# A change to a kernel

A Trainium2 kernel in Tile. Each change is traced through the code before it is run; then its result is given, and at the end why.

## The inputs

From the reference program:

~~~python
D_MODEL = 1024
BATCH = 1
SEQ = 1024
DEPTH = 2
CTX_LEN = 256
GRID_W = 64
N_MIXERS = 4
MLP_HIDDEN = 4 * D_MODEL
N_MOD = 6
NORM_EPS = 1e-6
NEG_INF = -1e30
ATTN_HEADS = 16
ATTN_KV_HEADS = 4
ATTN_GROUP = ATTN_HEADS // ATTN_KV_HEADS
HEAD_DIM = D_MODEL // ATTN_HEADS
WINDOW = 128
ATTN_BLOCK = 128
ROPE_BASE = 10000.0
ROPE_AXIS_DIM = HEAD_DIM // 2
ROPE_FREQS = ROPE_AXIS_DIM // 2
GLA_HEADS = 4
GLA_KEY_DIM = D_MODEL // 2
GLA_VAL_DIM = D_MODEL
GLA_DK = GLA_KEY_DIM // GLA_HEADS
GLA_DV = GLA_VAL_DIM // GLA_HEADS
GLA_GATE_RANK = 16
GLA_TAU = 16.0
SCAN_CHUNK = 64
RWKV_HEAD_SIZE = 64
RWKV_HEADS = D_MODEL // RWKV_HEAD_SIZE
RWKV_DECAY_RANK = 64
RWKV_AAA_RANK = 64
RWKV_GATE_RANK = 128
RWKV_LN_EPS = 64e-5
L2_EPS = 1e-12
HGRN_EXPAND = 128
HGRN_HEADS = D_MODEL // HGRN_EXPAND
HGRN_FORGET_DIM = HGRN_HEADS * HGRN_EXPAND
HGRN_IN_DIM = D_MODEL // HGRN_HEADS
N_ATTN_LAYERS = (DEPTH + 3) // N_MIXERS
N_GLA_LAYERS = (DEPTH + 2) // N_MIXERS
~~~

The reference program's inputs, by name, type and shape:

~~~text
x: float32 [1, 1024, 1024]
c: float32 [1, 1024]
ctx: float32 [1, 256, 1024]
c_ctx: float32 [1024]
w_mod: float32 [2, 1024, 6144]
b_mod: float32 [2, 6144]
g_pre_mix: float32 [2, 1024]
g_post_mix: float32 [2, 1024]
g_pre_mlp: float32 [2, 1024]
g_post_mlp: float32 [2, 1024]
w_mlp_in: float32 [2, 1024, 4096]
w_mlp_out: float32 [2, 4096, 1024]
attn_w_qkv: float32 [1, 1024, 1536]
attn_w_o: float32 [1, 1024, 1024]
attn_sink: float32 [1, 16]
gla_w_in: float32 [1, 1024, 3072]
gla_w_gate_down: float32 [1, 2, 1024, 16]
gla_w_gate_up: float32 [1, 2, 16, 512]
gla_gate_bias: float32 [1, 2, 512]
gla_g_norm: float32 [1, 256]
gla_w_o: float32 [1, 1024, 1024]
rwkv_mix: float32 [0, 6, 1024]
rwkv_w_rkv: float32 [0, 3, 1024, 1024]
rwkv_w0: float32 [0, 2, 1024]
rwkv_w_down: float32 [0, 2, 1024, 64]
rwkv_w_up: float32 [0, 2, 64, 1024]
rwkv_a0: float32 [0, 2, 1024]
rwkv_a_down: float32 [0, 2, 1024, 64]
rwkv_a_up: float32 [0, 2, 64, 1024]
rwkv_g_down: float32 [0, 1024, 128]
rwkv_g_up: float32 [0, 128, 1024]
rwkv_k_k: float32 [0, 1024]
rwkv_k_a: float32 [0, 1024]
rwkv_r_k: float32 [0, 16, 64]
rwkv_ln_w: float32 [0, 1024]
rwkv_ln_b: float32 [0, 1024]
rwkv_w_o: float32 [0, 1024, 1024]
hgrn_w_in: float32 [0, 1024, 3072]
hgrn_w_f: float32 [0, 2, 1024, 1024]
hgrn_lb: float32 [2, 1024]
hgrn_g_norm: float32 [0, 128]
hgrn_w_o: float32 [0, 1024, 1024]
~~~

## The kernel

This version passes the check below. Parts that the changes do not touch are left out, as marked.

~~~python
import heapq
import math
from contextlib import ExitStack
import numpy as np
import concourse.bass as bass
import concourse.tile as tile
from concourse import mybir
from concourse.masks import make_identity
F32 = mybir.dt.float32
F32R = mybir.dt.float32r
AF = mybir.ActivationFunctionType
ALU = mybir.AluOpType
PSUM = bass.MemoryType.PSUM
DRAM = bass.MemoryType.DRAM
P = 128
D = 1024
KT = D // P
SEQ = 1024
CTX = 256
NC_T = CTX // P
NL_T = SEQ // P
NT = NC_T + NL_T
HID = 4096
HEADS = 16
KVH = 4
HD = 64
GRID_W = 64
EPS = 1e-6
# ... lines 29 to 31 left out
DV = 256
# ... lines 33 to 39 left out
        self.kb, self.groups = kb, groups
        self.at = {i: (g, n) for g, grp in enumerate(groups) for n, i in enumerate(grp)}
        self.slots = [None] * len(groups)
# ... lines 43 to 50 left out
    def pieces(self, i):
        g, n = self.at[i]
        sl = self.alloc(g)
        per = KT // len(sl[0])
        ts = slice(P * n, P * (n + 1))
        return [(per * j, per * (j + 1), sl[0][j][:, :, ts], sl[1][j][:, :, ts]) for j in range(len(sl[0]))]
    def group(self, g, k):
        sl = self.slots[g]
        per = KT // len(sl[0])
        return tuple(sl[part][k // per][:, k % per, :] for part in range(2))
    def tile(self, i, k):
        g, n = self.at[i]
        return tuple(a[:, P * n : P * (n + 1)] for a in self.group(g, k))
# ... lines 64 to 66 left out
    def at(self, t, f):
        heapq.heappush(self.items, (max(t, self.now), self.n, f))
        self.n += 1
# ... lines 70 to 74 left out
class MlpIn:
    def __init__(self, kb, l, halves, ctx):
        self.kb, self.l, self.halves, self.ctx = kb, l, halves, ctx
        self.at = {i: (h, n) for h, tiles in enumerate(halves) for n, i in enumerate(tiles)}
        self.raw, self.ops = {}, {}
# ... lines 80 to 89 left out
        ts = slice(P * n, P * (n + 1))
        kb.modulated(xn, self.l, 1, kb.stream(i), put=lambda k: self.quarter(h, k // 4)[k % 4 // 2][:, k % 2, ts])
# ... lines 92 to 100 left out
        kb, raw = self.kb, self.raw
# ... lines 102 to 107 left out
    def apart(self, j, c):
        src = self.raw[{1: (0, 0), 2: (0, 1), 3: (0, 1), 4: (1, 1), 5: (0, 0), 6: "M", 7: (1, 0)}[j]][c]
        hi, lo = (self.kb.u((P, 2, 512), F32R, f"o{j}{p}") for p in "hl")
        self.kb.split(src, hi, lo)
        self.ops.setdefault(j, []).extend((hi[:, k, :], lo[:, k, :]) for k in range(2))
class Weights:
    def __init__(self, one):
        self.one, self.got = one, []
    def load(self, n=1):
        for _ in range(min(n, KT - len(self.got))):
            self.got.append(self.one(len(self.got)))
    def __getitem__(self, k):
        self.load(k + 1 - len(self.got))
        return self.got[k]
class Backbone:
# ... lines 123 to 128 stand in the diff
        self.hp = es.enter_context(tc.tile_pool(name="hp", bufs=6))
        self.pp = es.enter_context(tc.tile_pool(name="pp", bufs=1, space=PSUM))
        self.dp = es.enter_context(tc.tile_pool(name="dp", bufs=1, space=DRAM))
    def nm(self, s):
        self.n += 1
        return f"{s}_{self.n}"
    def u(self, shape=(P, 1024), dt=F32, s="u"):
        free = int(np.prod(shape[1:]))
        tl = self.up.tile([P, 1024], dt, tag="u", name=self.nm(s))
        if len(shape) == 4:
            return tl[:, :free].rearrange("p (a b c) -> p a b c", a=shape[1], b=shape[2])
        if len(shape) == 3:
            return tl[:, :free].rearrange("p (a b) -> p a b", a=shape[1])
        return tl[:, :free]
    def half(self, s="h", dt=F32):
        return self.hp.tile([P, 512], dt, tag="half", name=self.nm(s))
    def small(self, w, s="sm"):
        return self.sm.tile([P, w], F32, tag=f"s{w}", name=self.nm(s), bufs=12 if w == 2 else 6)
    def const(self, shape, s, dt=F32, tag=None):
# ... lines 148 to 153 stand in the diff
        self.nc.scalar.copy(hi, src)
        self.nc.vector.tensor_tensor(lo, src, hi.bitcast(F32), op=ALU.subtract)
    def weight(self, srcs, s="w"):
        raw = self.u(s=s + "r")
        for sl, ap in srcs:
            dst = raw[sl] if not callable(sl) else sl(raw)
            self.nc.sync.dma_start(dst, ap)
        hi, lo = self.u(dt=F32R, s=s + "h"), self.u(dt=F32R, s=s + "l")
        self.split(raw, hi, lo)
        return hi, lo
    def sums(self, c, out, a, b, op):
        (self.nc.gpsimd if c else self.nc.vector).tensor_tensor(out, a, b, op=op)
    def mm3(self, out, a, b, start, stop, onto=False):
        mm = self.nc.tensor.matmul
        mm(out, a[0], b[0], start=start, stop=False, skip_group_check=onto)
        mm(out, a[0], b[1], start=False, stop=False, skip_group_check=onto)
        mm(out, a[1], b[0], start=False, stop=stop, skip_group_check=onto)
    def rms(self, x, junk):
        ss = self.small(1, "ss")
        self.nc.scalar.activation(junk, x, AF.Square, accum_out=ss)
        return self.rstd(ss, 1, 1.0 / D)
# ... lines 175 to 191 left out
        rows = self.half("rows")[:40, :P]
# ... lines 193 to 217 left out
    def mod_sums(self, vectors):
        nc, t = self.nc, self.t
        units = [(l, j, k) for l, j in vectors for k in range(KT)]
        def load(n):
            l, j, k = units[n]
            raw = self.u(s="wm")
            nc.sync.dma_start(raw, t["w_mod"][l, P * k : P * (k + 1), D * j : D * (j + 1)])
            return raw
        raw = load(0)
        for n, (l, j, k) in enumerate(units):
            streams = range(2 if l == 0 or j < 2 else 1)
            if k == 0:
                acc = [self.u(s="ma") for _ in streams]
# ... lines 231 to 239 left out
            if k == KT - 1:
                self.mod_gate(l, j // 3, acc) if j % 3 == 2 else self.mod_columns(l, j, acc)
        yield
    def mod_columns(self, l, j, acc):
        nc = self.nc
        which = j // 3
        out = self.const([P, 2, KT], f"{'SG'[j % 3]}{l}{which}")
# ... lines 247 to 253 stand in the diff
                nc.vector.tensor_reduce(
                    out=col[:, 4 * q : 4 * (q + 1)], in_=pt.rearrange("p (c k) -> p c k", c=4), op=ALU.add,
                    axis=mybir.AxisListType.X,
                )
            nc.vector.tensor_tensor(col, col, self.bcol[:, l, KT * j : KT * (j + 1)], op=ALU.add)
            if j % 3 == 1:
                c0 = 16 * which + 8 * l
                nc.vector.scalar_tensor_tensor(col, col, 1.0, self.cols[:, c0 : c0 + KT], ALU.add, ALU.mult)
        self.pre.setdefault((l, which), [None, None])[1 - j % 3] = out
    def mod_gate(self, l, which, acc):
        nc, t = self.nc, self.t
# ... lines 265 to 271 stand in the diff
                cs = slice(512 * h, 512 * (h + 1))
                nc.sync.dma_start(bias[r : r + 32, :], t["b_mod"][l, c0 : c0 + D][cs].partition_broadcast(32))
                nc.sync.dma_start(gain[r : r + 32, :], t[key][l, cs].partition_broadcast(32))
                nc.tensor.matmul(
                    ps[r : r + 32, :], self.ones, acc[s % len(acc)][:, cs], start=True, stop=True, tile_position=(0, r)
                )
        gm = self.const([P, 512], f"gm{which}")
        nc.vector.tensor_tensor(gm, ps, bias, op=ALU.add)
        nc.vector.tensor_tensor(gm, gm, gain, op=ALU.mult)
        self.gm[l, which] = gm
    def mod_first(self):
        nc = self.nc
        G, S = (self.const([P, 2, KT], f"{n}00") for n in "GS")
# ... lines 285 to 288 left out
        def load(c):
            wm = [self.u((P, KT, P), s="wm") for _ in range(2)]
            for j in range(2):
                nc.sync.dma_start(wm[j], w[:, :, D * j + P * c : D * j + P * (c + 1)])
            return wm
        def step(c, wm):
            ps = self.ps1("mod")
# ... lines 296 to 305 left out
        def turn(c, m):
# ... lines 307 to 314 left out
            nc.vector.scalar_tensor_tensor(
                S[:, :, c], pc[:, 32:34], self.bcol[:, 0, c : c + 1], even[:, 0:2], ALU.add, ALU.add
            )
        return load, step, turn
    def gate_rows(self, l, which, s):
        nc = self.nc
        gm = self.gm[l, which]
# ... lines 322 to 328 stand in the diff
    def normed(self, x, junk=None):
        nc = self.nc
        xn = self.u(s="xn") if junk is None else x
        if junk is not None:
            x3 = x.rearrange("p (a b) -> p a b", a=junk.shape[1])
        r = self.rms(x, xn) if junk is None else self.rms(x3, junk)
        nc.vector.tensor_scalar(xn, x, r, None, ALU.mult)
        return xn
# ... lines 337 to 344 stand in the diff
            h = None if put else self.half("h").rearrange("p (k t) -> p k t", k=4)
            for k in range(4):
                kk = 4 * q + k
                to = put(kk) if put else h[:, k, :]
                src = pt[:, P * k : P * (k + 1)]
                sc, sh = G[:, s, kk : kk + 1], S[:, s, kk : kk + 1]
# ... lines 351 to 362 left out
        nc.vector.tensor_tensor(o, y, grow, op=ALU.mult)
# ... lines 364 to 368 left out
        src = t["ctx"][0, P * i : P * (i + 1), :] if i < NC_T else t["x"][0, P * (i - NC_T) : P * (i - NC_T + 1), :]
# ... lines 370 to 401 left out
        a, wq = h.tile(i, k), self.wq[k]
# ... lines 403 to 406 left out
    def first_tiles(self, xs, h, pre):
        nc = self.nc
        load, step, turn = self.mod_first()
        self.wq, self.wkv = [], []
        wm = [load(0)]
        xT = [self.u((P, 4, 2 * P), s="xT") for _ in range(2)]
        junk = h.alloc(0)[0][0]
        xn = [self.normed(xs.pop(0), junk) for _ in range(2)]
# ... lines 415 to 423 left out
        G, S = self.pre[0, 0]
# ... lines 425 to 469 left out
        st = {}
# ... lines 471 to 501 left out
        st = {}
        halves = (slice(0, 64), slice(64, 128))
# ... lines 504 to 522 left out
        def half(ap, i):
            v = ap.rearrange("p (g two f) -> p g two f", two=2, f=16)[:, :, i, :]
            return v.rearrange("p (h a) f -> p h a f", a=2)
# ... lines 526 to 530 left out
        x1, x2 = half(x, 0), half(x, 1)
        t3 = self.half("t3")[:, :w]
        nc.gpsimd.tensor_tensor(tmp(t3), x1, tab(1), op=ALU.mult)
        t1, t2 = self.half("t1")[:, :w], self.half("t2")[:, :w]
        nc.vector.tensor_tensor(tmp(t1), x1, tab(0), op=ALU.mult)
        nc.vector.tensor_tensor(tmp(t2), x2, tab(1), op=ALU.mult)
        nc.gpsimd.tensor_tensor(x2, x2, tab(0), op=ALU.mult)
        nc.vector.tensor_tensor(x1, tmp(t1), tmp(t2), op=ALU.subtract)
        nc.gpsimd.tensor_tensor(x2, x2, tmp(t3), op=ALU.add)
    def block(self, i):
        if i < NC_T:
            return 0, 0, CTX, self.mask[:, 384:640], list(range(NC_T))
        b = i - NC_T
        k0, k1 = max(b - 1, 0), min(b + 2, NL_T)
        nloc = P * (k1 - k0)
        if b == NL_T - 1:
            mask = self.mask.rearrange("p (a k) -> p a k", a=2)[:, :, 0:256]
        else:
            mask = self.mask[:, 384 - nloc : 640]
        return k0, k1, nloc + CTX, mask, [NC_T + k for k in range(k0, k1)] + list(range(NC_T))
    def scores(self, i, p, i4, qs):
        nc = self.nc
        k0, k1, w, mask, _ = self.block(i)
        off = 768 - w
        ps = [self.ps2("sc") for _ in range(2)]
# ... lines 556 to 568 left out
        nm, sums, den = self.small(2, "nm"), self.small(2, "sum"), self.small(2, "den")
        probs = []
        st = {"probs": probs, "nm": nm, "sums": sums, "den": den, "c0": c0}
# ... lines 572 to 582 left out
        nc.gpsimd.tensor_tensor(den, den, sums, op=ALU.add)
# ... lines 584 to 597 left out
        dst = self.u((P, 2, 512), s="pT")
        res = {}
        for c, part in enumerate(parts):
# ... lines 601 to 634 left out
        pairs = [(i, p, i4) for i in range(NT) for p in range(2) for i4 in range(4)]
# ... lines 636 to 672 left out
    def out_proj(self, o, wo, between):
        py = self.ps2("y")
        for k in range(KT):
            for n in range(2):
                sl = slice(512 * n, 512 * (n + 1))
                self.mm3(py[:, sl], (o[0][:, k, :], o[1][:, k, :]), (wo[k][0][:, sl], wo[k][1][:, sl]), k == 0, k == KT - 1)
            if k == KT // 2 - 1:
                between()
        return py
# ... lines 682 to 694 stand in the diff
        st = [{} for _ in range(n)]
        order = [(m, j) for j in (1, 2, 6, 7) for m in range(g)]
        for m in range(g):
            order += [(m, 5), (m, 4), (m, 3)] if m < g - 1 else [(m, 5), (g, 2), (m, 4), (g, 1), (m, 3)]
        for m in range(g, n):
            order += [(m, 6), (m, 5), (m, 7), (m + 1, 2), (m, 3), (m + 1, 1), (m, 4)]
        order = [(m, j) for m, j in order if m < n]
        if x.ctx:
# ... lines 703 to 709 left out
            order = full
        def load(m):
            s = st[m]
            s["r"] = [self.u((P, KT, P), s="wi") for _ in range(2)]
            for a, r in enumerate(s["r"]):
                c0 = P * (2 * m + a)
                nc.sync.dma_start(r, w_in[:, c0 : c0 + P].rearrange("(k p) n -> p k n", p=P))
            s["b"] = {11: s["r"][0][:, 0:4, :], 21: s["r"][0][:, 4:8, :], 12: s["r"][1][:, 0:4, :], 22: s["r"][1][:, 4:8, :]}
        def apart(m, j):
            s = st[m]
            src = s["M"] if j in (4, 6) else s["b"][{1: 11, 2: 21, 8: 12, 7: 12, 5: 11, 3: 22}[j]]
            op = self.u((P, 2, 4, P), F32R, f"wi{j}")
            self.split(src, op[:, 0], op[:, 1])
            s[j] = [(op[:, 0, k, :], op[:, 1, k, :]) for k in range(4)]
        def sums(m, j):
            s = st[m]
            b = s["b"]
            if j == 2:
                s["M"] = self.half("M").rearrange("p (k n) -> p k n", k=4)
            m2 = s.get("M")
            out, p, q, op = {
                3: (b[12], b[22], b[12], ALU.subtract),
                2: (m2, b[12], b[11], ALU.add),
                1: (b[11], b[22], m2, ALU.subtract),
                4: (m2, b[21], m2, ALU.subtract),
# ... lines 735 to 746 stand in the diff
                ph = self.half_bank("px")[:, :CTX]
                ops = s[1] + s[2] if j == "x0" else s[8] + s[3]
                for k in range(KT):
                    self.mm3(ph, ops[k], x.ctx.group(0, k), k == 0, k == KT - 1)
                s[j] = ph
                return
            bank = {5: "pc", 3: "pc", 2: "pb"}.get(j, "pa")
# ... lines 754 to 757 left out
            onto = j in (6, 7, 4, 3)
            for k in range(4):
                self.mm3(s[bank], s[j][k], x.ops[j][k], k == 0 and not onto, k == 3, onto)
        def after(m, j):
# ... lines 762 to 768 left out
            done = s.setdefault("done", set())
# ... lines 770 to 773 left out
            for need, part, bank, a, half in ((1, 2, "pb", 0, 0), (6, 3, "pc", 1, 0), (7, 5, "pc", 1, 1)):
                if j in (need, part) and {need, part} <= done:
                    t = s["s", need]
                    nc.vector.tensor_tensor(t, s[bank], t, op=ALU.add)
                    nc.scalar.activation(t, t, AF.Relu)
                    out(m, a, half, t)
            if j == 4:
                t = self.half("s4")
# ... lines 782 to 790 stand in the diff
            at[o] = t
            t += 2.56
        for m, j in order:
            tl.at(at[m, j], lambda m=m, j=j: step(m, j))
            tl.at(at[m, j] + 2.56, lambda m=m, j=j: after(m, j))
            if j in ("x0", "x1"):
                tl.at(at[m, j] + 7, lambda m=m, j=j: put_x(m, int(j[1])))
        lead = 5.2
        for m in range(n):
            when = {j: at[m, j] - lead for j in range(1, 8)}
# ... lines 801 to 813 left out
        for c in range(2):
            tl.at(at[0, 2] - 6, lambda c=c: x.apart(2, c))
            tl.at(at[0, 6] - 2, lambda c=c: x.apart(6, c))
            tl.at(at[0, 7] - 3, lambda c=c: x.apart(7, c))
            tl.at(at[0, 5] - 4, lambda c=c: x.apart(5, c))
            tl.at(at[0, 4] - 4, lambda c=c: x.apart(4, c))
            tl.at(at[0, 3] - 4, lambda c=c: x.apart(3, c))
# ... lines 821 to 1024 stand in the diff
        self.reset, self.zc = tail[:, :512].bitcast(F32), tail[:, 512:]
        nc.gpsimd.memset(self.reset, 1.0)
        nc.gpsimd.memset(self.reset.rearrange("p (c t) -> p c t", t=P)[:, :, 0:1], 0.0)
        ones = self.half("ones")[:, :P]
        nc.gpsimd.memset(ones, 1.0)
        tri = self.half("tri")[:, :P]
# ... lines 1031 to 1033 left out
        self.after = self.const([P, P], "after", mybir.dt.int32)
# ... lines 1035 to 1045 left out
    def gla_col_load(self, c0, q):
        raw = self.u((P, 2, 512), s="wgr")
        src = self.t["gla_w_in"][0][256 * q : 256 * (q + 1), c0 : c0 + 512]
        self.nc.sync.dma_start(raw, src.rearrange("(a p) n -> p a n", p=P))
        return raw
    def gla_col_apart(self, raw):
        hi, lo = (self.u((P, 2, 512), F32R, "wg" + x) for x in "hl")
        self.split(raw, hi, lo)
        return [(hi[:, a, :], lo[:, a, :]) for a in range(2)]
    def gla_head_weights(self, c0):
        src = self.t["gla_w_in"][0][:, c0 : c0 + P].rearrange("(k p) n -> p k n", p=P)
        hi, lo = self.weight([(lambda r: r.rearrange("p (k n) -> p k n", k=KT), src)], "wh")
# ... lines 1058 to 1063 left out
    def gla_v(self, h, i, w, hp):
        if (hp, i // 2) not in self.gv:
            self.gv[hp, i // 2] = self.u((P, 2, 512), s="gv")
        self.nc.scalar.copy(self.gv[hp, i // 2][:, i % 2, :], self.rows_proj(h, i, w))
    def gla_og(self, h, i, w, n):
        nc = self.nc
        og, px = self.half("og"), self.rows_proj(h, i, w)
        nc.scalar.activation(og, px, AF.Exp, scale=-1.0)
        nc.scalar.activation(og, og, AF.Ln, bias=1.0)
        nc.scalar.activation(og, og, AF.Exp, scale=-1.0)
        nc.vector.tensor_tensor(og, og, px, op=ALU.mult)
# ... lines 1075 to 1079 left out
        raw = self.u((P, KT, P), s="gd")
# ... lines 1081 to 1087 left out
        raw = self.u((P, 2, 512), s="gu")
# ... lines 1089 to 1216 left out
        pt = self.ps1("kT")
# ... lines 1218 to 1244 left out
        order = list(reversed(range(NC_T))) + list(reversed(range(NC_T, NT)))
# ... lines 1246 to 1304 left out
        on = self.u(s="on")
        ss = self.small(4, "ss4")
        for hd in range(GH):
# ... lines 1308 to 1311 left out
        for hd in range(GH):
# ... lines 1313 to 1317 left out
        hi, lo = self.u((P, KT, P), F32R, "oh"), self.u((P, KT, P), F32R, "ol")
# ... lines 1319 to 1326 left out
    def stream(self, i):
        return 1 if i < NC_T else 0
    def run(self):
# ... lines 1330 to 1332 left out
        groups = [[0, 1], [2, 3, 4, 5], [6, 7, 8, 9]]
# ... lines 1334 to 1375 left out
        rows = ready["rows"]
        later = self.const([P, 768], "later", tag="rope")
        self.gnorm, self.junk = later[:, :DV], later[:, DV:].bitcast(mybir.dt.bfloat16)
# ... lines 1379 to 1389 left out
            def onward(s):
                h.take(xn.pop(s), tiles[s])
                if tiles[s] == h.halves[0][-1]:
                    for c in range(2):
                        h.apart(1, c)
# ... lines 1395 to 1411 left out
        first = {}
        pairs = [(i, i + 4) for i in groups[1]]
        tl = Timeline()
        store = self.hidden_store(True)
        t1 = self.mlp_hidden(tl, 0, h1, store, 2)
# ... lines 1417 to 1423 left out
        more = self.mod_sums([(0, 5)] + [(1, j) for j in range(6)])
        def gla_first(s):
            first.setdefault("rows", {})[s] = self.gate_rows(0, 1, s)
        tl.at(1, rest[0])
        tl.at(10, rest[1])
        for n in range(56):
# ... lines 1430 to 1480 stand in the diff
            return self.gla_head_weights(P * 4 + P * head), self.gla_head_weights(P * head)
        def heads_ready(n, hp):
            if n == 4:
                ready["w"] = weights(2 * hp)
# ... lines 1485 to 1511 left out
        wv = self.gla_col_weights(1536)
# ... lines 1513 to 1519 left out
        on = {}
# ... lines 1521 to 1525 left out
        row = self.gate_rows(1, 0, 0)
        x3d = [self.dp.tile([P, D], F32, name=f"x3d{i}") for i in range(NL_T)]
        h3 = MlpIn(self, 1, groups[1:], None)
        tl = Timeline()
        store = self.hidden_store(False)
        t1 = self.mlp_hidden(tl, 0, h3, store, 3)
# ... lines 1532 to 1542 left out
        last, ends = {"x": {}}, {}
        tl.at(1, rest[0])
        tl.at(7, rest[1])
        def last_rows():
            last["row"] = self.gate_rows(1, 1, 0)
# ... lines 1548 to 1589 stand in the diff
        Backbone(es, tc, t, out).run()
def rope_tables():
    f = np.arange(16, dtype=np.float32)
    inv = np.float32(10000.0) ** (-f * np.float32(2.0) / np.float32(32.0))
    pos = np.arange(SEQ)
    row, col = (pos // GRID_W).astype(np.float32), (pos % GRID_W).astype(np.float32)
# ... lines 1596 to 1618 left out
~~~

## The check

Each version is built for the chip and then run in the instruction-level simulator with its race detector on. The run must end, and the outputs must be finite and agree with the reference within bounds. A version can fail by a data race, a semaphore race, a deadlock, NaN or inf, wrong values, a read of memory that it has not written, or a refusal by the build. The simulator fills memory that was never written with NaN and refuses most reads of bytes that still belong to an earlier tile. Tile gives a tile its slot at its first write; tiles of one tag take their slots in the order in which the code first writes them, while other ready work may be reordered; a deadlock over slots is found when the kernel is built. The race detector takes semaphore waits and drains, with what follows from them, as order. Queue order serves between TensorE's matmuls and transposes, except in the row-tile case below; on another engine it does not order a compute instruction's write after an earlier compute instruction's read, whatever the distance. It also counts as data races, when nothing orders them, two engines on one PSUM bank and 32-partition quadrant, reads included; two matmuls from different row tiles of one tiling mode into one bank and quadrant; and two Pool instructions in which different Q7 cores both read or both write the same 16 partitions, the cores being counted from each operand's start partition. A wait on an engine's compute instruction covers its earlier compute instructions. Most reads of SBUF or PSUM bytes last written under another tensor's name are refused, padding included.

## Change 1, to the kernel above

~~~diff
--- before.py
+++ after.py
@@ -123,6 +123,7 @@
     def __init__(self, es, tc, t, out):
         self.tc, self.nc, self.t, self.out = tc, tc.nc, t, out
         self.n = 0
+        self.tight = False
         self.cp = es.enter_context(tc.tile_pool(name="cp", bufs=1))
         self.sm = es.enter_context(tc.tile_pool(name="sm", bufs=4))
         self.up = es.enter_context(tc.tile_pool(name="up", bufs=SLOTS))
@@ -148,6 +149,8 @@
         return self.cp.tile(list(shape), dt, tag=tag or s, name=s)
     def ps2(self, s="s"):
         return self.pp.tile([P, 1024], F32, tag="s", name=self.nm(s), bufs=2)
+    def bank(self, s):
+        return self.half_bank(s) if self.tight else self.ps1(s)
     def ps1(self, s="b"):
         return self.pp.tile([P, 512], F32, tag="b", name=self.nm(s), bufs=4)
     def split(self, src, hi, lo):
@@ -247,7 +250,7 @@
         for s, a in enumerate(acc):
             col = out[:, s, :]
             for q in range(2):
-                pt = self.ps1("modT")
+                pt = self.bank("modT")
                 for c in range(4):
                     kk = 4 * q + c
                     nc.tensor.transpose(pt[:, P * c : P * (c + 1)], a[:, P * kk : P * (kk + 1)], self.ident)
@@ -265,7 +268,7 @@
         bias, gain = self.half("brow"), self.half("gp")
         c0 = D * (3 * which + 2)
         key = ("g_post_mix", "g_post_mlp")[which]
-        ps = self.ps1("mod")
+        ps = self.bank("mod")
         for s in range(2):
             for h in range(2):
                 r = 32 * (2 * s + h)
@@ -322,7 +325,7 @@
         row = self.u(s="grow")
         for j in range(2):
             r = 32 * (2 * s + j)
-            pb = self.ps1("grow")
+            pb = self.bank("grow")
             nc.tensor.matmul(pb, self.ident[:, r : r + 1].to_broadcast([P, P]), gm, start=True, stop=True)
             nc.scalar.copy(row[:, 512 * j : 512 * (j + 1)], pb)
         return row
@@ -337,8 +340,9 @@
     def modulated(self, xn, l, which, s, dst=(), put=None):
         nc = self.nc
         G, S = self.pre[l, which]
+        both = self.ps2("xt") if self.tight else None
         for q in range(2):
-            pt = self.ps1("xt")
+            pt = both[:, 512 * q : 512 * (q + 1)] if self.tight else self.ps1("xt")
             for k in range(4):
                 kk = 4 * q + k
                 nc.tensor.transpose(pt[:, P * k : P * (k + 1)], xn[:, P * kk : P * (kk + 1)], self.ident)
@@ -682,13 +686,13 @@
     def half_bank(self, s):
         return self.ps2(s)[:, :512]
     def hidden_store(self, ctx):
-        return [
-            (
-                self.dp.tile([P, 4, 2, P], F32, name=self.nm("hd")),
-                self.dp.tile([P, 2, P], F32, name=self.nm("hc")) if ctx else None,
-            )
-            for _ in range(HID // P)
-        ]
+        lat = [self.dp.tile([P, 2, 512], F32, name=self.nm("hd")) for _ in range(HID // P)]
+        if not ctx:
+            return lat, None
+        return lat, {
+            (r, a, kh): self.dp.tile([P, 8, P], F32, name=self.nm("hc"))
+            for r in range(2) for a in range(2) for kh in range(2)
+        }
     def mlp_hidden(self, tl, t0, x, store, g):
         nc, w_in = self.nc, self.t["w_mlp_in"][x.l]
         n = HID // P // 2
@@ -735,12 +739,12 @@
             }[j]
             nc.gpsimd.tensor_tensor(out, p, q, op=op)
         def squared(t, dst):
-            nc.gpsimd.tensor_tensor(dst, t, t, op=ALU.mult)
+            nc.scalar.activation(dst, t, AF.Square)
         def out(m, a, half, t):
             s = st[m]
             if ("h", a) not in s:
-                s["h", a] = self.u((P, 4, 2, P), s="h")
-            squared(t.rearrange("p (i t) -> p i t", i=4), s["h", a][:, :, half, :])
+                s["h", a] = self.u((P, 2, 512), s="h")
+            squared(t, s["h", a][:, half, :])
         def step(m, j):
             s = st[m]
             if j in ("x0", "x1"):
@@ -782,9 +786,10 @@
                 nc.scalar.activation(t, s["pa"], AF.Relu)
                 out(m, 0, 1, t)
         def put(m, a):
-            nc.sync.dma_start(store[2 * m + a][0], st[m]["h", a])
+            nc.sync.dma_start(store[0][2 * m + a], st[m]["h", a])
         def put_x(m, a):
-            nc.sync.dma_start(store[2 * m + a][1], st[m][f"x{a}"].rearrange("p (s t) -> p s t", s=2))
+            for r in range(2):
+                nc.sync.dma_start(store[1][r, a, m // 8][:, m % 8, :], st[m][f"x{a}"][:, P * r : P * (r + 1)])
         t = t0
         at = {}
         for o in order:
@@ -821,204 +826,160 @@
         tl.at(at[0, 6] + 0.5, lambda: x.last_sums(1))
         tl.at(at[0, 7], lambda: x.last_sums(4))
         return t
-    def mlp_out(self, tl, t0, l, pairs, sizes, store, finish, halved=False):
+    def mlp_out(self, tl, t0, l, pairs, store, split_last, done):
         nc, w_out = self.nc, self.t["w_mlp_out"][l]
+        lat_store, ctx_store = store
         ctx = [p for p, (i, _) in enumerate(pairs) if i < NC_T]
-        lat = [p for p in range(len(pairs)) if p not in ctx]
-        acc = {}
+        np_ = len(pairs)
+        mm = 0.68
+        step = mm * np_
+        order = (1, 6, 7, 4, 5, 3, 2)
+        when, t = {}, t0
+        for kh in range(2):
+            for k in order:
+                for j in range(8):
+                    when[kh, k, j] = t
+                    t += step
+        end = t
+        acc, banks, seen = {}, {}, set()
         quarter = {11: (0, 0), 12: (0, 1), 21: (1, 0), 22: (1, 1)}
-        seen = set()
-        def parcel(n, width, s):
-            per = 1024 // width
-            units = [self.u((P, per, width), s=s) for _ in range(-(-n // per))]
-            return [units[j // per][:, j % per, :] for j in range(n)]
-        def read(k, p, bank):
-            c = {1: 11, 6: 12, 7: 22, 4: 21, 5: 22, 3: 12, 2: 11}[k]
-            i = pairs[p][quarter[c][0]]
-            cs = slice(512 * quarter[c][1], 512 * (quarter[c][1] + 1))
+        k2, k3, raw, ops = {}, {}, {}, {}
+        c2, c3, craw, cops = {}, {}, {}, {}
+        def unit(s):
+            return self.u((P, 2, 512), s=s)
+        def hid(dst, m, q):
+            r, a = quarter[q]
+            nc.sync.dma_start(dst, lat_store[2 * m + a][:, r, :])
+        def wgt(dst, m, q):
+            a, c = quarter[q]
+            un = 2 * m + a
+            nc.sync.dma_start(dst, w_out[P * un : P * (un + 1), 512 * c : 512 * (c + 1)])
+        def fetch(kh, k, j):
+            m = 8 * kh + j
+            if k == 6:
+                k3[m], raw[k, m] = unit("k3"), unit("wh")
+                hid(k3[m][:, 0, :], m, 21)
+                wgt(k3[m][:, 1, :], m, 12)
+                hid(raw[k, m][:, 0, :], m, 22)
+                wgt(raw[k, m][:, 1, :], m, 22)
+                return
+            hq, wq = {1: (11, 11), 4: (22, 21), 5: (11, 22), 3: (12, 22), 2: (12, 21)}[k]
+            r = unit("k2" if k == 1 else "wh")
+            hid(r[:, 0, :], m, hq)
+            wgt(r[:, 1, :], m, wq)
+            if k == 1:
+                k2[m] = r
+            else:
+                raw[k, m] = r
+        def sums(kh, k, j):
+            m = 8 * kh + j
+            tt = nc.vector.tensor_tensor
+            if k == 6:
+                a, b, r = k2[m], k3[m], raw.pop((k, m))
+                tt(b[:, 0, :], a[:, 0, :], b[:, 0, :], op=ALU.subtract)
+                tt(b[:, 1, :], r[:, 1, :], b[:, 1, :], op=ALU.subtract)
+                tt(a[:, 0, :], r[:, 0, :], b[:, 0, :], op=ALU.subtract)
+                tt(a[:, 1, :], b[:, 1, :], a[:, 1, :], op=ALU.add)
+                return
+            a, r = k2[m], raw[k, m]
+            if k in (4, 5):
+                tt(r[:, 1, :], r[:, 1, :], a[:, 1, :], op=ALU.subtract)
+            if k == 5:
+                tt(r[:, 0, :], a[:, 0, :], r[:, 0, :], op=ALU.add)
+            if k == 3:
+                tt(r[:, 0, :], r[:, 0, :], a[:, 0, :], op=ALU.subtract)
+        def apart(kh, k, j):
+            m = 8 * kh + j
+            src = k2[m] if k in (1, 6) else k3[m] if k == 7 else raw[k, m]
+            hi, lo = (self.u((P, 2, 512), F32R, "o" + x) for x in "hl")
+            self.split(src, hi, lo)
+            ops[k, m] = hi, lo
+        def cload(dst, kh, q):
+            nc.sync.dma_start(dst, ctx_store[(*quarter[q], kh)])
+        def cfetch(kh, k):
+            def one(q):
+                x = self.u((P, 8, P), s="cx")
+                cload(x, kh, q)
+                return x
+            if k == 1:
+                c2[kh] = one(11)
+            elif k == 6:
+                c3[kh], craw[kh, k] = one(21), one(22)
+            elif k != 7:
+                craw[kh, k] = one({4: 22, 5: 11, 3: 12, 2: 12}[k])
+        def csums(kh, k):
+            tt = nc.vector.tensor_tensor
+            if k == 6:
+                tt(c3[kh], c2[kh], c3[kh], op=ALU.subtract)
+                tt(c2[kh], craw[kh, k], c3[kh], op=ALU.subtract)
+            elif k == 5:
+                tt(craw[kh, k], c2[kh], craw[kh, k], op=ALU.add)
+            elif k == 3:
+                tt(craw[kh, k], craw[kh, k], c2[kh], op=ALU.subtract)
+        def capart(kh, k):
+            src = c2[kh] if k in (1, 6) else c3[kh] if k == 7 else craw[kh, k]
+            hi, lo = (self.u((P, 8, P), F32R, "c" + x) for x in "hl")
+            self.split(src, hi, lo)
+            cops[kh, k] = hi, lo
+        def product(kh, k, j, p):
+            m = 8 * kh + j
+            chain = 0 if k in (1, 6, 7, 4) else 1 if k in (5, 3) else 2
+            if j == 0 and k in (1, 5, 2):
+                banks[p, chain] = self.half_bank("px") if p in ctx else self.ps1("p")
+            hi, lo = ops[k, m]
+            if p in ctx:
+                a = [x[:, j, :] for x in cops[kh, k]]
+            else:
+                q = p - len(ctx)
+                a = [x[:, 0, P * q : P * (q + 1)] for x in (hi, lo)]
+            onto = k in (6, 7, 4, 3)
+            self.mm3(banks[p, chain], a, (hi[:, 1, :], lo[:, 1, :]), j == 0 and not onto, j == 7, onto)
+        def read(kh, k, p):
+            chain = 0 if k in (1, 6, 7, 4) else 1 if k in (5, 3) else 2
+            r, c = quarter[{1: 11, 6: 12, 7: 22, 4: 21, 5: 22, 3: 12, 2: 11}[k]]
+            i = pairs[p][r]
+            cs = slice(512 * c, 512 * (c + 1))
             if i not in acc:
                 acc[i] = self.u(s="acc")
-            if (c, p) in seen:
-                nc.vector.tensor_add(acc[i][:, cs], acc[i][:, cs], bank)
+            if (i, c) in seen:
+                nc.vector.tensor_add(acc[i][:, cs], acc[i][:, cs], banks[p, chain])
             else:
-                seen.add((c, p))
-                nc.scalar.copy(acc[i][:, cs], bank)
-        class Block:
-            pass
-        def weights(b):
-            nu = len(b.F)
-            b.wop, b.w = {}, {}
-            def load(which):
-                for j, un in enumerate(b.F if which == 0 else b.S):
-                    r = self.u(s="wu")
-                    nc.sync.dma_start(r, w_out[P * un : P * (un + 1), :])
-                    for c in range(2):
-                        b.w[which, c, j] = r[:, 512 * c : 512 * (c + 1)]
-            def sums(k, j):
-                if k == 2 and (2, 0) not in b.w:
-                    for n, m in enumerate(parcel(nu, 512, "wM")):
-                        b.w[2, n] = m
-                w, m = b.w, b.w.get((2, j))
-                out, x, y, op = {
-                    3: (w[0, 1, j], w[1, 1, j], w[0, 1, j], ALU.subtract),
-                    2: (m, w[0, 1, j], w[0, 0, j], ALU.add),
-                    1: (w[0, 0, j], w[1, 1, j], m, ALU.subtract),
-                    4: (m, w[1, 0, j], m, ALU.subtract),
-                }[k]
-                nc.gpsimd.tensor_tensor(out, x, y, op=op)
-            def apart(k, j):
-                src = b.w[{1: (0, 0, j), 2: (1, 0, j), 3: (1, 1, j), 4: (2, j), 5: (0, 0, j), 6: (2, j), 7: (0, 1, j)}[k]]
-                op = self.u((P, 2, 512), F32R, f"wu{k}")
-                self.split(src, op[:, 0], op[:, 1])
-                b.wop.setdefault(k, []).append((op[:, 0], op[:, 1]))
-            return load, sums, apart
-        def hidden(b):
-            nu = len(b.F)
-            b.hop, b.h = {}, {}
-            def load(which):
-                units = b.F if which == 0 else b.S
-                for j, un in enumerate(units):
-                    r = self.u((P, 4, 2, P), s="hr")
-                    nc.sync.dma_start(r, store[un][0])
-                    for a in range(2):
-                        b.h[a, which, j] = r[:, :, a, :]
+                seen.add((i, c))
+                nc.scalar.copy(acc[i][:, cs], banks[p, chain])
+            if kh == 1:
+                what = {5: "whole", 3: "half", 2: "whole"}.get(k)
+                if what:
+                    done(what, i, acc[i] if what == "half" else acc.pop(i))
+        for kh in range(2):
+            for n, k in enumerate(order):
+                for j in range(8):
+                    late = kh == 1 and k == 2 and j >= 8 - split_last
+                    t = when[kh, k, j]
+                    if late:
+                        n0 = 8 - split_last
+                        t = when[kh, k, n0] - 0.65 * (split_last - 1) + 1.35 * (j - n0)
+                    ts = t - 4.5
+                    if k == 6:
+                        ts = when[kh, 1, 0] + (1.35 * j + 0.6) * step
+                    if k != 7:
+                        tl.at((t if k == 1 else ts) - 9, lambda kh=kh, k=k, j=j: fetch(kh, k, j))
+                    if k not in (1, 7, 2):
+                        tl.at(ts, lambda kh=kh, k=k, j=j: sums(kh, k, j))
+                    tl.at(t - 3.6, lambda kh=kh, k=k, j=j: apart(kh, k, j))
+                    for p in range(np_):
+                        tp = t + mm * p
+                        if late:
+                            tp = when[kh, k, 8 - split_last] + mm * (split_last * p + j - 8 + split_last)
+                        tl.at(tp, lambda kh=kh, k=k, j=j, p=p: product(kh, k, j, p))
+                        if j == 7:
+                            tl.at(tp + mm + 0.2, lambda kh=kh, k=k, p=p: read(kh, k, p))
                 if ctx:
-                    r = self.u((P, nu, 2 * P), s="hx")
-                    for j, un in enumerate(units):
-                        nc.sync.dma_start(r[:, j, :], store[un][1].rearrange("p s t -> p (s t)"))
-                    r = r.rearrange("p j (s t) -> p j s t", s=2)
-                    for a in range(2):
-                        b.h[a, which, nu] = r[:, :, a, :]
-            def sums(k, j):
-                if k == 2 and (2, 0) not in b.h:
-                    for n, m in enumerate(parcel(nu, 512, "hM")):
-                        b.h[2, n] = m.rearrange("p (i t) -> p i t", i=4)
-                    if ctx:
-                        b.h[2, nu] = self.half("hM")[:, : P * nu].rearrange("p (j t) -> p j t", j=nu)
-                h, m = b.h, b.h.get((2, j))
-                out, x, y, op = {
-                    3: (h[1, 0, j], h[0, 0, j], h[1, 0, j], ALU.subtract),
-                    2: (m, h[1, 1, j], h[1, 0, j], ALU.subtract),
-                    1: (h[0, 0, j], m, h[0, 0, j], ALU.add),
-                    4: (m, h[0, 1, j], m, ALU.subtract),
-                }[k]
-                nc.gpsimd.tensor_tensor(out, x, y, op=op)
-            def apart(k, j):
-                src = b.h[
-                    {1: (0, 0, j), 2: (0, 1, j), 3: (2, j), 4: (1, 1, j), 5: (0, 0, j), 6: (2, j), 7: (1, 0, j)}[k]
-                ]
-                n = 4 if j < nu else nu
-                op = self.u((P, 2, n, P), F32R, f"h{k}")
-                self.split(src, op[:, 0], op[:, 1])
-                b.hop.setdefault(k, []).append(op)
-            return load, sums, apart
-        def products(b, k, bank, ops):
-            onto = k in (6, 7, 4, 3)
-            for j in range(len(b.F)):
-                self.mm3(bank, ops(k, j), b.wop[k][j], j == 0 and not onto, j == len(b.F) - 1, onto)
-        def spread(t0, t1, fs):
-            for n, f in enumerate(fs):
-                tl.at(t0 + (t1 - t0) * n / len(fs), f)
-        dur = 0.64
-        def block(b, t):
-            nu = len(b.F)
-            order = (1, 6, 7, 4, 5, 3, 2)
-            d = dur * nu * len(pairs)
-            when = {k: t + d * n for n, k in enumerate(order)}
-            w, h = weights(b), hidden(b)
-            for which in range(2):
-                tl.at(t - 2.3 * d + 0.3 * d * which, lambda which=which: (w[0](which), h[0](which)))
-            def of(n, w_keys, h_keys):
-                fs = [(w[n], k, j) for k in w_keys for j in range(nu)]
-                fs += [(h[n], k, j) for k in h_keys for j in range(nu + bool(ctx))]
-                fs.sort(key=lambda f: ((w_keys + h_keys).index(f[1]), f[2]))
-                return [lambda f=f: f[0](f[1], f[2]) for f in fs]
-            e = 1.5
-            spread(when[1] - 1.5 * d - e, when[1] - 0.1 * d - e, of(1, [3, 2], [3, 2]))
-            for k in order:
-                spread(when[k] - d - e, when[k] - e, of(2, [k], [k]))
-            spread(when[6] - e, when[7] - e, of(1, [1, 4], []))
-            spread(when[7] - e, when[4] - e, of(1, [], [1]))
-            spread(when[4] - e, when[5] - e, of(1, [], [4]))
-            banks = {}
-            def part(k, p):
-                if k in (1, 5, 2):
-                    banks[p, k == 1] = self.half_bank("px") if p in ctx else self.ps1("p")
-                if p in ctx:
-                    ops = lambda k, j: [b.hop[k][nu][:, c, j, :] for c in range(2)]
-                else:
-                    ops = lambda k, j: [b.hop[k][j][:, c, p - len(ctx), :] for c in range(2)]
-                products(b, k, banks[p, k in (1, 6, 7, 4)], ops)
-            for k in order:
-                for n, p in enumerate(ctx + lat):
-                    tp = when[k] + dur * nu * n
-                    tl.at(tp, lambda k=k, p=p: part(k, p))
-                    tl.at(tp + dur * nu + 0.3, lambda k=k, p=p: read(k, p, banks[p, k in (1, 6, 7, 4)]))
-            return t + 7 * d
-        def last_block(units, t):
-            tiles = sorted(i for pair in pairs for i in pair)
-            d = dur * len(units) * 2
-            raw, w, h, x = {}, {}, {}, {}
-            def load_w(n):
-                raw[n] = self.u(s="wu")
-                nc.sync.dma_start(raw[n], w_out[P * units[n] : P * (units[n] + 1), :])
-            def load_h(n):
-                raw["h", n] = self.u((P, 4, 2, P), s="hr")
-                nc.sync.dma_start(raw["h", n], store[units[n]][0])
-            def load_x():
-                raw["x"] = self.u((P, len(units), 2 * P), s="hx")
-                for n, un in enumerate(units):
-                    nc.sync.dma_start(raw["x"][:, n, :], store[un][1].rearrange("p s t -> p (s t)"))
-            def apart(src, shape, to, n):
-                to[n] = [self.u(shape, F32R, s="la") for _ in range(2)]
-                self.split(src, *to[n])
-            def tile_products(i, halved):
-                lhsT = []
-                for n in range(len(units)):
-                    if i < NC_T:
-                        lhsT.append([part[:, n, P * i : P * (i + 1)] for part in x[0]])
-                    else:
-                        half, j = divmod(i - NC_T, 4)
-                        lhsT.append([part[:, j, half, :] for part in h[n]])
-                odd = i % 2 == 1 and not ctx
-                py = None if odd else self.ps2("py")
-                banks = [self.ps1("py") for _ in range(2)] if odd else [py[:, 512 * c : 512 * (c + 1)] for c in range(2)]
-                for c, bank in enumerate(banks):
-                    cs = slice(512 * c, 512 * (c + 1))
-                    for n in range(len(units)):
-                        self.mm3(bank, lhsT[n], [part[:, cs] for part in w[n]], n == 0, n == len(units) - 1)
-                    if halved:
-                        nc.vector.tensor_add(acc[i][:, cs], acc[i][:, cs], bank)
-                        finish(i, acc[i], c)
-                return banks if odd else [py]
-            def end(i, py):
-                w = D // len(py)
-                for c, bank in enumerate(py):
-                    nc.vector.tensor_add(acc[i][:, w * c : w * (c + 1)], acc[i][:, w * c : w * (c + 1)], bank)
-                finish(i, acc.pop(i))
-            for n in range(len(units)):
-                tl.at(t - 24 + n, lambda n=n: load_w(n))
-                tl.at(t - 24 + n, lambda n=n: load_h(n))
-                tl.at(t - 10 + 2 * n, lambda n=n: apart(raw.pop(n), (P, 1024), w, n))
-                tl.at(t - 10 + 2 * n, lambda n=n: apart(raw.pop(("h", n)), (P, 4, 2, P), h, n))
-            if ctx:
-                tl.at(t - 24, load_x)
-                tl.at(t - 10, lambda: apart(raw.pop("x"), (P, len(units), 2 * P), x, 0))
-            py = {}
-            for n, i in enumerate(tiles):
-                if halved and i == tiles[-1]:
-                    tl.at(t + d * n, lambda i=i: tile_products(i, True))
-                else:
-                    tl.at(t + d * n, lambda i=i: py.update({i: tile_products(i, False)}))
-                    tl.at(t + d * (n + 1), lambda i=i: end(i, py.pop(i)))
-            return t + d * len(tiles)
-        t, u0 = t0, 0
-        for nu in sizes:
-            b = Block()
-            b.F, b.S = range(u0, u0 + nu), range(u0 + nu, u0 + 2 * nu)
-            u0 += 2 * nu
-            t = block(b, t)
-        return t, last_block(range(u0, HID // P), t)
+                    t = when[kh, k, 0]
+                    tl.at(t - 14, lambda kh=kh, k=k: cfetch(kh, k))
+                    if k in (6, 5, 3):
+                        tl.at(t - 7, lambda kh=kh, k=k: csums(kh, k))
+                    tl.at(t - 4.6, lambda kh=kh, k=k: capart(kh, k))
+        return {k: when[1, k, 0] for k in order}, when[1, 2, 8 - split_last], end
     def gla_consts(self):
         nc, t = self.nc, self.t
         tail = self.const([P, 768], "tail", F32R, tag="mask")
@@ -1430,51 +1391,63 @@
             tl.at(30 + n * (t1 - 60) / 56, lambda: next(more))
         x2d = [self.dp.tile([P, D], F32, name=f"x2d{i}") for i in range(NL_T)]
         h2 = Acts(self, groups)
-        x1, xn = {}, {}
+        self.gla_consts()
+        first["wv"], raws, x1, xn, rs = [], [], {}, {}, {}
         def load_x1(i):
             x1[i] = self.u(s="x1")
             nc.sync.dma_start(x1[i], x1d[i])
-        rs = {}
-        def finish0(i, y):
-            if i < NT:
-                if i == 0:
-                    load_x1(0)
-                if i + 1 < NT:
-                    load_x1(i + 1)
-                rs[i] = self.rms(y, self.junk)
-            if 1 <= i <= NT:
-                x2 = xn[i - 1]
-                nc.vector.scalar_tensor_tensor(x2, x2, rs.pop(i - 1), x1.pop(i - 1), ALU.mult, ALU.add)
-                if i - 1 >= NC_T:
-                    nc.sync.dma_start(x2d[i - 1 - NC_T], x2)
-            if 3 <= i <= NT + 2:
-                self.modulated(xn.pop(i - 3), 1, 0, self.stream(i - 3), h2.pieces(i - 3))
-            if i < NT:
-                nc.gpsimd.tensor_tensor(y, y, first["rows"][self.stream(i)], op=ALU.mult)
-                xn[i] = y
-            if 1 <= i <= NT:
-                to = self.u(s="xn")
-                rs[i - 1] = self.rms(x2, to)
-                xn[i - 1] = x2, to
-            if 2 <= i <= NT + 1:
-                x2, to = xn[i - 2]
-                nc.vector.tensor_scalar(to, x2, rs.pop(i - 2), None, ALU.mult)
-                xn[i - 2] = to
-            if i >= 4:
-                self.gla_v(h2, i - 4, first["wv"], 0)
-        self.gla_consts()
-        t2, t3 = self.mlp_out(tl, t1, 0, [(0, 1)] + pairs, (3, 3, 3, 3, 3), store, finish0)
-        first["wv"] = []
-        raws = []
+        def residual0(i, y):
+            rs[i] = self.rms(y, self.junk)
+            nc.vector.tensor_tensor(y, y, first["rows"][self.stream(i)], op=ALU.mult)
+            xn[i] = y
+        def residual1(i):
+            x2 = xn[i]
+            nc.vector.scalar_tensor_tensor(x2, x2, rs.pop(i), x1.pop(i), ALU.mult, ALU.add)
+            if i >= NC_T:
+                nc.sync.dma_start(x2d[i - NC_T], x2)
+            to = self.u(s="xn")
+            rs[i] = self.rms(x2, to)
+            xn[i] = x2, to
+        def residual2(i):
+            x2, to = xn[i]
+            nc.vector.tensor_scalar(to, x2, rs.pop(i), None, ALU.mult)
+            xn[i] = to
+        def onward(i):
+            self.modulated(xn.pop(i), 1, 0, self.stream(i), h2.pieces(i))
+        spots = {}
+        def finish0(what, i, y):
+            if what == "half":
+                return
+            t = spots[i]
+            tl.at(t, lambda: residual0(i, y))
+            tl.at(t + 2.5, lambda: residual1(i))
+            tl.at(t + 5, lambda: residual2(i))
+            tl.at(t + 7, lambda: onward(i))
+        def tighten(on):
+            self.tight = on
+        tl.at(t1 - 1, lambda: tighten(True))
+        ts, tp, te = self.mlp_out(tl, t1, 0, [(0, 1)] + pairs, store, 4, finish0)
+        early, late = [1] + groups[2], [0] + groups[1]
+        gap = (tp - ts[3] - 22) / 5
+        for n, i in enumerate(early):
+            spots[i] = ts[3] + 5 + gap * n
+        for n, i in enumerate(late):
+            spots[i] = tp + 0.68 * 4 * (n + 1) + 1 + 2.8 * n
+        for i in early + late:
+            tl.at(spots[i] - 6, lambda i=i: load_x1(i))
         for n in range(4):
-            tl.at(t2 - 26 + n, lambda n=n: raws.append(self.gla_col_load(1024, n)))
-            tl.at(t2 - 14 + 3 * n, lambda: first["wv"].extend(self.gla_col_apart(raws.pop(0))))
+            tl.at(te - 26 + n, lambda n=n: raws.append(self.gla_col_load(1024, n)))
+            tl.at(te - 14 + 3 * n, lambda: first["wv"].extend(self.gla_col_apart(raws.pop(0))))
         for s in range(2):
-            tl.at(t2 - 26 + 6 * s, lambda s=s: gla_first(s))
-        tl.at(t2 - 12, lambda: next(more))
+            tl.at(ts[5] - 10 + 4 * s, lambda s=s: gla_first(s))
+        tl.at(ts[5] + 2, lambda: next(more))
+        at = te
+        for i in early + late:
+            at = max(at, spots[i] + 12)
+            tl.at(at, lambda i=i: self.gla_v(h2, i, first["wv"], 0))
+            at += 5.45
         tl.run()
-        for i in range(NT, NT + 4):
-            finish0(i, None)
+        self.tight = False
         lat = range(NC_T, NT)
         ready = {}
         def weights(head):
@@ -1548,42 +1521,49 @@
         def load_x3(i):
             x = last["x"][i] = self.u(s="x3")
             nc.sync.dma_start(x, x3d[i - NC_T])
-        def finish1(i, y, n=None):
-            x, row = last["x"][i], last["row"]
-            if n is None:
+        def scaled(i, o, r, halves):
+            for k in range(halves):
+                sl = slice(D // halves * k, D // halves * (k + 1))
+                nc.vector.scalar_tensor_tensor(o[:, sl], o[:, sl], r, last["x"][i][:, sl], ALU.mult, ALU.add)
+                nc.sync.dma_start(self.out[0, P * (i - NC_T) : P * (i - NC_T + 1), sl], o[:, sl])
+        def finish1(what, i, y):
+            row = last["row"]
+            if i in groups[2]:
                 r = self.rms(y, self.junk)
                 o = self.u(s="xo")
                 nc.vector.tensor_tensor(o, y, row, op=ALU.mult)
-                ends[i] = o, r
-                if i > NC_T:
-                    output(i - 1)
+                scaled(i, o, r, 1)
                 return
-            sl = slice(512 * n, 512 * (n + 1))
-            if n == 0:
+            c = 1 if what == "half" else 0
+            sl = slice(512 * c, 512 * (c + 1))
+            if c:
                 ends[i] = self.u(s="xo"), self.small(2, "ss")
             o, ss = ends[i]
-            nc.scalar.activation(self.junk[:, sl], y[:, sl], AF.Square, accum_out=ss[:, n : n + 1])
-            if n == 0:
-                nc.gpsimd.tensor_scalar(ss[:, 0:1], ss[:, 0:1], 1.0 / D, EPS, ALU.mult, ALU.add)
-                nc.vector.tensor_tensor(o[:, sl], y[:, sl], row[:, sl], op=ALU.mult)
-                output(i - 1)
+            nc.scalar.activation(self.junk[:, sl], y[:, sl], AF.Square, accum_out=ss[:, c : c + 1])
+            nc.vector.tensor_tensor(o[:, sl], y[:, sl], row[:, sl], op=ALU.mult)
+            if c:
+                nc.gpsimd.tensor_scalar(ss[:, 1:2], ss[:, 1:2], 1.0 / D, EPS, ALU.mult, ALU.add)
                 return
             r = self.small(1, "rs")
-            nc.gpsimd.tensor_scalar(r, ss[:, 1:2], 1.0 / D, ss[:, 0:1], ALU.mult, ALU.add)
+            nc.gpsimd.tensor_scalar(r, ss[:, 0:1], 1.0 / D, ss[:, 1:2], ALU.mult, ALU.add)
             nc.gpsimd.tensor_tensor(r, r, self.mhalf[:, :1], op=ALU.pow)
-            nc.vector.tensor_tensor(o[:, sl], y[:, sl], row[:, sl], op=ALU.mult)
-            for k in range(2):
-                sl = slice(512 * k, 512 * (k + 1))
-                nc.vector.scalar_tensor_tensor(o[:, sl], o[:, sl], r, x[:, sl], ALU.mult, ALU.add)
-                nc.sync.dma_start(self.out[0, P * (i - NC_T) : P * (i - NC_T + 1), sl], o[:, sl])
-        def output(i):
-            o, r = ends.pop(i)
-            nc.vector.scalar_tensor_tensor(o, o, r, last["x"][i], ALU.mult, ALU.add)
-            nc.sync.dma_start(self.out[0, P * (i - NC_T) : P * (i - NC_T + 1), :], o)
-        t2, t3 = self.mlp_out(tl, t1, 1, pairs, (4, 4, 3, 3), store, finish1, True)
-        tl.at(t2 - 10, last_rows)
-        for n, i in enumerate(lat):
-            tl.at(t2 + (t3 - t2) * n / 8 - 8, lambda i=i: load_x3(i))
+            scaled(i, o, r, 2)
+        spots = {}
+        def spaced(what, i, y):
+            t = spots.get((what, i))
+            if t is None:
+                finish1(what, i, y)
+            else:
+                tl.at(t, lambda: finish1(what, i, y))
+        self.tight = True
+        ts, tp, te = self.mlp_out(tl, t1, 1, pairs, store, 5, spaced)
+        for n, i in enumerate(groups[2]):
+            spots["whole", i] = ts[3] + 3 + 5.5 * n
+            tl.at(ts[3] - 5 + 5.5 * n, lambda i=i: load_x3(i))
+        for n, i in enumerate(groups[1]):
+            spots["half", i] = ts[2] + 2 + 2.7 * n
+            tl.at(ts[2] + 4 + 2.7 * n, lambda i=i: load_x3(i))
+        tl.at(ts[5] - 10, last_rows)
         tl.run()
 def backbone(tc, t, out):
     with ExitStack() as es:
~~~

### Trace

1. Hunks in order.
 - `self.tight` and `bank()` choose tag `s` (`half_bank`, 2 slots of two banks) or tag `b` (4 slots of one bank). `mod_columns`, `mod_gate` and `gate_rows` now go through `bank`.
 - `modulated` takes one `ps2` tile for both halves when tight.
 - `hidden_store` returns 32 DRAM tiles `[P, 2, 512]`, plus 8 context tiles `[P, 8, P]` keyed `(r, a, kh)`.
 - In `mlp_hidden`, `squared` moves from Pool to ScalarE, `h` becomes `(P, 2, 512)`, and `put`/`put_x` change with it.
 - `mlp_out` is rewritten: two K halves `kh`, seven products, 8 steps `j`, new `done` calls.
 - `run` layer 0 gets `residual0..2`, `onward`, `spots`, `tighten`. Layer 1 gets `scaled`, `finish1`, `spaced`.

2. Store layout. `squared(t, s["h", a][:, half, :])` writes 512 columns of row half `half`; `put` sends the whole tile to `store[0][2 * m + a]`. `hid` reads `lat_store[2 * m + a][:, r, :]`, both `[P, 512]`. `put_x` fills `[:, m % 8, :]` of `store[1][r, a, m // 8]` for m = 0..15, which are the 8 rows of each kh, and `cload` reads `(*quarter[q], kh)`, the same key. The earliest loads are `fetch(0,1,0)` at t1-9 for m=0 and `cfetch(0,1)` at t1-14 for m=0..7. Placement of x0 steps and the `put` calls is left out; with 16 values of m before t1, the first eight lie far back. Shapes agree.

3. Is the algebra right? Start: k2=(A11,B11), k3=(A21,B12), r=(A22,B22). At k=6 the four lines give b0=A11-A21, b1=B22-B12, a0=A22-b0=A21+A22-A11, a1=b1+B11.
 - k=7 uses (b0,b1).
 - k=4 uses A22 and B21-a1, the negated product.
 - k=5 has B22-a1=B12-B11 and a0+A11=A21+A22.
 - k=3 has A12-a0 with B22. k=2 has A12·B21.
 - Reads: k=1 and 2 into C11; 1+6 and 5+3 into C12; 1+6+7 and 5 into C22; 1+6+7+4 into C21.
 These are the correct sums. `csums` repeats the hidden half identically.

4. Does k=6's in-place change of k2 come before `apart(1)` reads it? Layer 0 has step 3.4. `apart(1,j)` runs at when+3.4j-3.6, `sums(6,j)` at when+(1.35j+0.6)·3.4. For j=0 that is -3.6 against 2.04; for j=7, 20.2 against 34.2. `apart(6,7)` is at 15·3.4-3.6=47.4, after 34.2. For the context, `capart(1)` is at -4.6 and `csums(6)` at 27.2-7=20.2. Python order is right, so Tile's dependencies follow it.

5. Late steps, `split_last` 4: j=4..7 have `apart` at tp-5.55, -4.2, -2.85 and -1.5, and p=0 products at tp+0, 0.68, 1.36, 2.04. With 5 steps the last is at -0.8 against 2.72. Each bank still sees j in order with `start` only at j=0. The final read at tp+0.68·4·(p+1)+0.2 follows product j=7.

6. PSUM slots of tag `b`: four latent pairs hold all four. Could a new chain be blocked? The k=4, j=7 read for p is issued at t+0.68p+0.88; the k=5 bank for the same p is first written at t+step+0.68p, step 3.4 or 2.72. The old bank's last reader is always issued earlier. The same distance holds for k=3 to 2 and between kh halves. At t1, the hidden layer's final `after` sits at the same time but with a lower heap number, so it is traced before `product(0,1,0,0)`.

7. Who else wants `b` meanwhile? `gate_rows`, `mod_gate`, `mod_columns` and `modulated` switch at t1-1 to `s`. The context chain holds one `s` slot, leaving one for these users, each contiguous in the trace. `rows_proj` is left out; `gla_v` first runs at te, when p=1..3's last reads have been issued, so a slot of either tag becomes free. No cycle appears here.

8. Are PSUM readers safe? `read` touches a bank that the next k accumulates into with `start=False`. The intermediate group ends with `stop` at j=7, and the next k's product is issued afterwards, ordered by Tile on that bank. The Trainium skill's PSUM page says `first_mm` clears the whole bank's bits; only one chain lives in each bank, and the clear occurs only at k in (1,5,2), j=0. In tight `modulated`, halves 0:512 and 512:1024 are different banks. VectorE adds have one PSUM input, as that page requires.

9. `read` keeps `acc[i]` keyed by tile and `seen` by `(i, c)`: in kh=0, k=1, 6, 7, 4 copy all four quarters first, then everything adds. `whole` at k=5 pops row-1 tiles after C21 (k=4) and C22 are complete. `half` at k=3 hands over C12 and `whole` at k=2 pops row 0. No later read needs a popped tile.

10. Layer 0 finish. ts[2]-ts[3]=27.2 and tp-ts[2]=13.6, so gap=(40.8-22)/5=3.76. Early spots start at ts[3]+5, after all k=5 reads. Late spots tp+2.72(n+1)+1+2.8n follow each done call at tp+2.72(p+1)+0.2, and `late` matches p order. `load_x1` at spot-6 precedes `residual1` at +2.5. `gla_v` at spot+12 or later follows `onward` at +7; `wv` is complete at te-5.

11. Does `mod_gate(1, 1)` overwrite tag `gm1` before `gla_first` uses it? `gla_first` is at ts[5]-10 and -6; the last `next(more)` is at ts[5]+2. The old gm's reads are traced first, so one slot suffices.

12. Slots of tag `u`; SLOTS is not printed. New peak in kh=1, k=6: acc 10, k2 8, k3 8, ops about 6, context about 6, so 38. The old layout in a 3-unit context block: acc 10, 6 wu, 6 hr, 2 hx, 2 wM, 2 hM, and up to 14 operands, so about 42. Near te: h2 12, acc 5 or 6, wv 8, late ops 8, rows 2, x1 1 or 2, again about 38. No excess is visible, though the total cannot be settled.

13. Layer 1. `load_x3` for groups[2] at ts[3]-5+5.5n precedes finish at +3+5.5n. For groups[1], loads at ts[2]+4+2.7n precede `whole` at ts[2]+8.16+3.4(p+1)+0.2. `half` at ts[2]+2+2.7n comes before the same tile's `whole`, so `ends[i]` exists; four `ss` tiles fit 12 slots. ss[1]/D+EPS is the pointer scalar added to ss[0]/D, then pow, which is the right reciprocal root. `last_rows` at ts[5]-10 precedes all uses.

14. Weighing: algebra, event order and bank turnover all close. The riskiest new access is the latent chain's reuse of the four `b` banks, closed by the read at `tp + mm + 0.2` falling before the next chain's `t + mm * p`. The remaining risk is the unprinted SLOTS, as a slot deadlock. The forecast is a pass.

Verdict before the run: it passes the check (chance of passing: 79 in 100).

### Result

The version passed the check. It also gave the right result on a Trainium2 chip.

## Why change 1 passed

A near version deadlocked:

~~~text
DeadlockException: Deadlock detected!
Tile gm1_11319 (needed by I-11320, InstTensorTensor from kernel.py::282) is waiting for a slot of tag 'gm1' (without tag= or offset=, a tile's tag is its name) of pool 'cp' (bufs=1); all of that tag's slots are held by gm1_7984.
Tile grow_2338_12989 (needed by I-12990, InstMatmult from kernel.py::329) is waiting for a slot of tag 's' of pool 'pp' (bufs=2); all of that tag's slots are held by mod_2089_11306, px_2237_12271.
If the tiles on a line above must be live at the same time, raise bufs= for their tag or give some of them another tag.
  line 1595, in kernel: with tile.TileContext(nc, schedule_with_timeline_sim=True) as tc:
~~~

From that version to this one:

~~~diff
--- before.py
+++ after.py
@@ -1441,5 +1441,5 @@
         for s in range(2):
             tl.at(ts[5] - 10 + 4 * s, lambda s=s: gla_first(s))
-        tl.at(t1 + 60, lambda: next(more))
+        tl.at(ts[5] + 2, lambda: next(more))
         at = te
         for i in early + late:
~~~

The place that the near version breaks is the last step of `more`, which writes the layer 1 `gm1` into the slot that layer 0's `gm1` holds until its last reader. That tag lives in pool `cp`, `bufs=1`. The readers are the matmuls in `gate_rows(0, 1, s)`, called by `gla_first`, and under `tight` both `mod_gate` and `gate_rows` take their PSUM from tag `s`, which has two slots.

With a step of 0.68·5 = 3.4, one product lasts 27.2, so `ts[5]` is t1+299.2. `gla_first` runs at t1+289.2 and t1+293.2, and `tl.at(ts[5] + 2, lambda: next(more))` at t1+301.2, so the old reads come first in the code.

The near version has `tl.at(t1 + 60, ...)` instead, ahead of those reads. Its message then closes a ring: the new gm1 waits for gm1_7984; the `grow` matmul, a reader of the old gate tile, waits for a slot of `s`; mod_2089 holds one slot until the gm1 addition reads it, and the context chain's px_2237 the other. The message names neither what that grow reads nor why px_2237 stays held. By the code, the next grow after the moved line is that of `gla_first(0)`, which reads `self.gm[0, 1]`, the only older tile of tag `gm1`. Also by the code, the context chain cannot end before it: `apart(1, 4, 7)` at t1+292.2 takes its `u` tiles after the grow's `row`, and the chain's last product needs them.

The deciding rule, from Tile's first-write order and the message: a new tile of a one-slot tag must follow the old tile's last read whenever that read needs a slot of a tag of which the new writer's input holds one and all the others stay held until that read.

The trace in hindsight. The forecast was right. Step 11 decided it: it put `gla_first` at `ts[5]-10` and `-6`, before the last `next(more)` at `ts[5]+2`, exactly the order the near version reverses. Step 7 supplied the other half, one free slot of `s` beside the context chain, but did not join the two into the ring. Step 14 ranked the `b` banks as riskiest, while the near run shows the order around `gm1` to be the fragile one. Step 12 rested on an unprinted `SLOTS` and rough counts, and left out the `raw` tiles of k=6; step 2 on unprinted `put` placement; step 7 on unprinted `rows_proj`. The pass settles that slots suffice in this version.

To carry over. When a change moves work between PSUM tags and reschedules it, check for each one-slot tag that the old tile's last reader is written before the next tile's writer and that writer's input, or else that this reader can get its own PSUM slot while the writer's input holds one.
